# A change to a kernel

A Trainium2 kernel in Tile. Each change is traced through the code before it is run; then its result is given, and at the end why.

## The inputs

From the reference program:

~~~python
D_MODEL = 1024
BATCH = 1
SEQ = 1024
DEPTH = 1
GRID_W = 64
CTX_LEN = 256
N_HEADS = 8
HEAD_DIM = 64
ATTN_W = N_HEADS * HEAD_DIM
WIN_ROWS_MAX = 8
WIN_COLS = 16
FOURIER_GROUPS = 4
FOURIER_GROUP_DIM = 64
FOURIER_W = FOURIER_GROUPS * FOURIER_GROUP_DIM
CONV_W = 256
CONV_K = 31
N_BRANCHES = 3
NORM_EPS = 1e-6
IN_SIZES = (ATTN_W,) * 4 + (FOURIER_W,) * 2 + (CONV_W,) * 3 + (D_MODEL,) * N_BRANCHES
IN_W = sum(IN_SIZES)
kernel_name = 'hybrid_natten_fourier_conformer_prefix_block'
_drawn_inputs = setup_inputs
def setup_inputs(seed: int = 0) -> dict:
    key = jax.random.key(seed)
    ks = jax.random.split(key, 20)
    def nrm(k, shape, s):
        return jax.random.normal(k, shape, jnp.float32) * s
    return {
        'x': nrm(ks[0], (BATCH, SEQ, D_MODEL), 1.0),
        'c': nrm(ks[1], (BATCH, D_MODEL), 1.0),
        'ctx': nrm(ks[2], (BATCH, CTX_LEN, D_MODEL), 1.0),
        'c_ctx': nrm(ks[3], (D_MODEL,), 1.0),
        'w_mod': nrm(ks[4], (DEPTH, D_MODEL, 3 * D_MODEL), 0.5 * D_MODEL ** -0.5),
        'b_mod': nrm(ks[5], (DEPTH, 3 * D_MODEL), 0.01),
        'g_pre': 1.0 + nrm(ks[6], (DEPTH, D_MODEL), 0.02),
        'g_post': 1.0 + nrm(ks[7], (DEPTH, D_MODEL), 0.02),
        'w_in': nrm(ks[8], (DEPTH, D_MODEL, IN_W), D_MODEL ** -0.5),
        'rpb': nrm(ks[9], (DEPTH, N_HEADS, 2 * WIN_ROWS_MAX - 1, 2 * WIN_COLS - 1), 0.5),
        'w_four': nrm(ks[10], (DEPTH, FOURIER_W, FOURIER_W), FOURIER_W ** -0.5),
        'conv_dw': nrm(ks[11], (DEPTH, CONV_K, CONV_W), CONV_K ** -0.5),
        'conv_db': nrm(ks[12], (DEPTH, CONV_W), 0.01),
        'conv_ln_g': 1.0 + nrm(ks[13], (DEPTH, CONV_W), 0.02),
        'conv_ln_b': nrm(ks[14], (DEPTH, CONV_W), 0.01),
        'w_pw': nrm(ks[15], (DEPTH, CONV_W, CONV_W), CONV_W ** -0.5),
        'p_attn': nrm(ks[16], (DEPTH, ATTN_W, D_MODEL), ATTN_W ** -0.5),
        'p_four': nrm(ks[17], (DEPTH, FOURIER_W, D_MODEL), FOURIER_W ** -0.5),
        'p_conv': nrm(ks[18], (DEPTH, CONV_W, D_MODEL), CONV_W ** -0.5),
        'w_out': nrm(ks[19], (DEPTH, D_MODEL, D_MODEL), D_MODEL ** -0.5),
    }
def setup_inputs(seed=0):
    import zlib
    import numpy as np
    out = dict(_drawn_inputs(seed))
    spreads = {}
    factors = {'b_mod': 5.172,
     'g_pre': 6.523,
     'g_post': 25.982,
     'rpb': 5.323,
     'conv_db': 50.985,
     'conv_ln_g': 39.654,
     'conv_ln_b': 64.0}
    for name, (base, spread) in spreads.items():
        noise = np.random.default_rng([zlib.crc32(name.encode()), seed]).standard_normal(out[name].shape)
        drawn = base * np.exp(spread * noise) if base else spread * noise
        out[name] = jnp.asarray(drawn.astype(out[name].dtype))
    for name, factor in factors.items():
        out[name] = (out[name] * factor).astype(out[name].dtype)
    return out
~~~

## The kernel

This version passes the check below. Parts that the changes do not touch are left out, as marked.

~~~python
import math
from contextlib import ExitStack
import numpy as np
import concourse.bass as bass
import concourse.tile as tile
from concourse import mybir
from concourse._compat import with_exitstack
from concourse.masks import make_identity
F32 = mybir.dt.float32
F32R = mybir.dt.float32r
BF16 = mybir.dt.bfloat16
AF = mybir.ActivationFunctionType
ALU = mybir.AluOpType
PSUM = bass.MemoryType.PSUM
DRAM = bass.MemoryType.DRAM
P = 128
D = 1024
T = 1024
TC = 256
KT = D // P
EPS = 1e-6
NEG = -1.0e30
GW = 64
ROWS = T // GW
CONV_K = 31
PADL = CONV_K // 2
RPB_R0 = 5
RPB_ROWS = 26
RPB_PITCH = 32
# ... lines 30 to 32 left out
COL_BSH, COL_BSC, COL_GPRE, COL_C, COL_DB, COL_LG, COL_LB, COL_DW = 0, 8, 16, 24, 32, 34, 36, 38
NCOL = COL_DW + 2 * CONV_K
def dap(ap, offset, dims):
    return bass.AP(tensor=ap.tensor, offset=ap.offset + offset, ap=dims)
def f32(ap):
    return ap.bitcast(F32)
@with_exitstack
def block_kernel(ctx: ExitStack, tc: tile.TileContext, x, ctxt, cvec, cctx, wmodt, wgate,
                 rows2, cols, w_in, rpbp, w_four, w_pw, pst, w_out, masks, bdc, bds, dcos, dsin, out):
    nc = tc.nc
    pe, act, dve, pool, sp = nc.tensor, nc.scalar, nc.vector, nc.gpsimd, nc.sync
    def after(later, earlier):
        tc.add_manual_dep(later.ins, earlier.ins.name,
                          mybir.DependencyInfo(mybir.DependencyClass.NoSync, mybir.DependencyReason.DATA),
                          reason="issue order")
    def pools(stack, **kw):
        return stack.enter_context(tc.tile_pool(reuse_waits="tile", **kw))
    dpool = ctx.enter_context(tc.tile_pool(name="dpool", bufs=1, space=DRAM))
    vd = dpool.tile([T + TC, D], F32, name="vd")
    fcd = dpool.tile([8, P, T], F32, name="fcd")
    thd = dpool.tile([16, P, T], F32, name="thd")
    rsd = dpool.tile([1, T], F32, name="rsd")
    cst = ctx.enter_context(tc.tile_pool(name="cst", bufs=1))
    wp = ctx.enter_context(tc.tile_pool(name="wp", bufs=2))
    hstack = ctx.enter_context(ExitStack())
    hp = pools(hstack, name="hp", bufs=1)
    colt = cst.tile([P, NCOL], F32, name="colt")
    sp.dma_start(colt, cols)
    ident = cst.tile([P, P], F32, name="ident")
    make_identity(nc, ident)
    mhalf = cst.tile([P, 1], F32, name="mhalf")
    pool.memset(mhalf, -0.5)
    ones = cst.tile([P, P], F32, name="ones")
    pool.memset(ones, 1.0)
    hb = cst.tile([P, 4], F32, name="hb")
    dve.tensor_scalar(out=hb, in0=colt[:, COL_LG:COL_LG + 4], scalar1=0.5, scalar2=None, op0=ALU.mult)
    hh = [hp.tile([P, T], F32R, tag=f"hh{k}", name=f"hh{k}") for k in range(KT)]
    hl = [hp.tile([P, T], F32R, tag=f"hl{k}", name=f"hl{k}") for k in range(KT)]
    def split(src, hi, lo, lo_eng=None):
        return act.copy(hi, src), (lo_eng or pool).tensor_tensor(out=lo, in0=src, in1=f32(hi), op=ALU.subtract)
    wq = []
    held = []
    state = {"raw": 0, "spl": 0}
    def wreq(ap, k, n, parts=1):
        wq.append([ap, k, n, None, None, None, parts])
        return len(wq) - 1
    def emit_raw(i):
        while state["raw"] <= min(i, len(wq) - 1):
            e = wq[state["raw"]]
            t = wp.tile([P, e[1], e[2]], F32, tag="raw", bufs=2, name=f"raw{state['raw']}")
            sp.dma_start(t, e[0])
            e[3] = t
            state["raw"] += 1
    def emit_split(i):
        while state["spl"] <= min(i, len(wq) - 1):
# ... lines 88 to 93 left out
            e[4] = wp.tile([P, e[1], e[2]], F32R, tag="whi", name=f"whi{j}")
            e[5] = wp.tile([P, e[1], e[2]], F32R, tag="wlo", name=f"wlo{j}")
            for i in range(e[6]):
                ks = slice(i * e[1] // e[6], (i + 1) * e[1] // e[6])
                ops = split(e[3][:, ks], e[4][:, ks], e[5][:, ks])
                for op, prev in zip(ops, held):
                    after(op, prev)
            state["spl"] += 1
    def wget(i):
        emit_split(i)
        emit_raw(i + 1)
        emit_split(i + 1)
        emit_raw(i + 2)
        return wq[i][4], wq[i][5]
    def wcol(c0, parts=1):
        return wreq(w_in[:, c0:c0 + P].rearrange("(k p) c -> p k c", p=P), KT, P, parts)
    def mm3(ps, wh, wl, mh, ml, start, stop, **kw):
        pe.matmul(ps, wh, mh, start=start, stop=False, **kw)
        pe.matmul(ps, wh, ml, start=False, stop=False, **kw)
        pe.matmul(ps, wl, mh, start=False, stop=stop, **kw)
    def tokens_half(pm, wh, wl, half):
        ps = pm.tile([P, 512], F32, tag="m", name="ps")
        s = slice(half * 512, half * 512 + 512)
        for k in range(KT):
            mm3(ps, wh[:, k], wl[:, k], hh[k][:, s], hl[k][:, s], k == 0, k == KT - 1)
            if k % 2 == 1 and k < KT - 1:
                yield None
        yield ps
    def run(gen):
        ps = None
        for v in gen:
            if v is not None:
                ps = v
        return ps
# ... lines 128 to 133 left out
    def silu_row(src, tag):
        r = pz.tile([P, D], F32, tag="wmod", name=f"sr_{tag}", bufs=NB)[0:1]
        sp.dma_start(r, src)
        b = p0.tile([P, D], F32, name=f"sb_{tag}")
        for h in range(2):
            s = slice(h * 512, h * 512 + 512)
            ps = pst0.tile([P, 512], F32, tag="tp", name="ps")
            pe.matmul(ps, ones[0:1, :], r[:, s], start=True, stop=True)
            act.activation(b[:, s], ps, AF.Tanh, scale=0.5)
            dve.scalar_tensor_tensor(out=b[:, s], in0=b[:, s], scalar=1.0, in1=ps, op0=ALU.add, op1=ALU.mult)
        return b
    wts = {}
    def load_mod(kt):
        wts[kt] = []
        for s in range(2):
            t = pz.tile([P, D], F32, tag="wmod", name="wt", bufs=NB)
            sp.dma_start(t, wmodt[s * D + kt * P:s * D + (kt + 1) * P, :])
            wts[kt].append(t)
    def modulation(kt, row, av, sv):
        wt = wts[kt]
        jk = pz.tile([P, D], F32, tag="junk", name="jk", bufs=1)
        m = pz.tile([P, 1], F32, tag="mm", name="m")
# ... lines 156 to 164 left out
    def normed(src, i, pl, jp, jtag):
        xt = pl.tile([P, D], F32, name=f"x{i}")
        sp.dma_start(xt, src[i * P:(i + 1) * P, :])
        jk = jp.tile([P, D], F32, tag=jtag, name="sq", bufs=1)
        ss = pl.tile([P, 1], F32, tag="ss", name="ss", bufs=3)
        act.activation(jk, xt, AF.Square, accum_out=ss)
        ms = pl.tile([P, 1], F32, tag="ms", name="ms", bufs=3)
        dve.tensor_scalar(out=ms, in0=ss, scalar1=1.0 / D, scalar2=EPS, op0=ALU.mult, op1=ALU.add)
        rs = pl.tile([P, 1], F32, tag="rs", name="rs", bufs=3)
        pool.tensor_tensor(out=rs, in0=ms, in1=mhalf, op=ALU.pow)
        dve.tensor_scalar(out=xt, in0=xt, scalar1=rs, scalar2=None, op0=ALU.mult)
        return xt
    av = cst.tile([P, KT], F32, name="av")
    sv = cst.tile([P, KT], F32, name="sv")
    avc = cst.tile([P, KT], F32, name="avc")
    svc = cst.tile([P, KT], F32, name="svc")
    NB, LAG = 12, 3
# ... lines 182 to 187 left out
    c_ps = [[ps0.tile([P, 512], F32, name=f"c{c}_{h}") for h in range(2)] for c in range(3)]
    def w0_part(k):
        wr = pz.tile([P, 384], F32, tag="w0r", name="wr", bufs=3)
        sp.dma_start(wr, w_in[k * P:(k + 1) * P, CA0:CA0 + 384])
        w0[k] = [pz.tile([P, 384], F32R, tag=f"w0{x}", name=f"w0{x}", bufs=3) for x in "hl"]
        split(wr, *w0[k])
    def h_part(k, h):
        tp = pst0.tile([P, 512], F32, tag="tp", name="tp")
        for i in range(4):
            pe.transpose(tp[:, i * P:(i + 1) * P], xts[h * 4 + i][:, k * P:(k + 1) * P], ident)
        h32 = pz.tile([P, 512], F32, tag="h32", name="h32")
        s = slice(h * 512, h * 512 + 512)
        act.activation(h32, tp, AF.Identity, scale=av[:, k:k + 1], bias=sv[:, k:k + 1])
        return split(h32, hh[k][:, s], hl[k][:, s])
    def c_part(k, h):
        s = slice(h * 512, h * 512 + 512)
        for c in range(3):
            mm3(c_ps[c][h], w0[k][0][:, c * P:(c + 1) * P], w0[k][1][:, c * P:(c + 1) * P],
                hh[k][:, s], hl[k][:, s], k == 0, k == KT - 1)
# ... lines 207 to 210 left out
    for k in range(KT):
        if k + 1 < KT:
            load_mod(k + 1)
            w0_part(k + 1)
            mods.append(modulation(k + 1, crow, av, sv)[1])
        if k == 0:
            c_part(0, 0)
# ... lines 218 to 231 left out
    def wv(ch, kk):
        return wreq(w_in[kk * 512:(kk + 1) * 512, V0 + ch * 256:V0 + ch * 256 + 256]
                    .rearrange("(k p) c -> p k c", p=P), 4, 256, 2)
    def wdft(m, ch):
        return wreq(m[:, ch * 256:(ch + 1) * 256].rearrange("(k p) c -> p k c", p=P), 4, 256)
# ... lines 237 to 269 left out
    for b, d in [(1, 6)] + [(0, d) for d in range(0, 8, 2)]:
        pairs.append((b, d, [wcol((SA0, SF0)[b] + (d + i) * P, 0) for i in range(2)]))
    for d in range(8):
        i_p[d] = wreq(pst[:, d * P:(d + 1) * P].rearrange("(k p) c -> p k c", p=P), KT, P)
# ... lines 274 to 280 left out
    u = [cv.tile([P, T + CONV_K - 1], F32, name=f"u{c}") for c in range(2)]
    cacc = [cva.tile([P, T], F32, name=f"cacc{c}") for c in range(2)]
    for c in range(2):
        pool.memset(u[c][:, 0:PADL], 0.0)
        pool.memset(u[c][:, PADL + T:], 0.0)
    def glu(c, h, ca, cb):
        th = gt.tile([P, 512], F32, tag="gth", name="th")
        act.activation(th, cb, AF.Tanh, scale=0.5)
        s = slice(PADL + h * 512, PADL + h * 512 + 512)
        dve.scalar_tensor_tensor(out=u[c][:, s], in0=th, scalar=1.0, in1=ca, op0=ALU.add, op1=ALU.mult)
    dwt = cst.tile([P, 2 * CONV_K], F32, name="dwt")
    dve.tensor_scalar(out=dwt, in0=colt[:, COL_DW:COL_DW + 2 * CONV_K], scalar1=0.5, scalar2=None, op0=ALU.mult)
    def conv_gen(c):
        for k in range(CONV_K):
            w = dwt[:, c * CONV_K + k:c * CONV_K + k + 1]
            if k == 0:
                dve.tensor_scalar(out=cacc[c], in0=u[c][:, 0:T], scalar1=w,
                                  scalar2=colt[:, COL_DB + c:COL_DB + c + 1], op0=ALU.mult, op1=ALU.add)
            else:
                tc.keep_in_program_order(dve.scalar_tensor_tensor(
                    out=cacc[c], in0=u[c][:, k:k + T], scalar=w, in1=cacc[c], op0=ALU.mult, op1=ALU.add))
            yield
    for h in range(2):
        glu(0, h, c_ps[0][h], c_ps[2][h])
    ca1 = [cv.tile([P, 512], F32, name=f"ca1{h}") for h in range(2)]
# ... lines 306 to 308 left out
    def conv_all():
        for c in range(2):
            yield from conv_gen(c)
    conv = conv_all()
    def taps(n):
        for _ in range(n):
            next(conv, None)
# ... lines 316 to 318 left out
    held = []
    fx = ExitStack()
    kcp = pools(fx, name="kcp", bufs=1)
    kctx = [kcp.tile([P, 2, TC], F32R, name=f"kctx{p}") for p in range(4)]
    bx = ExitStack()
    hcp = pools(bx, name="hcp", bufs=1)
    ch_ = [hcp.tile([P, TC], F32R, name=f"ch{k}") for k in range(KT)]
    cl_ = [hcp.tile([P, TC], F32R, name=f"cl{k}") for k in range(KT)]
    yf = [hcp.tile([P, T], F32, name=f"yf{m}") for m in range(2)]
    fa = pools(bx, name="fa", bufs=1)
    uts = [fa.tile([P, T], F32, tag=f"fold{c}", name=f"ut{c}") for c in range(2)]
# ... lines 330 to 332 left out
    def put_k(dst, ps, s):
        for h_, (a, b) in enumerate(((0, 64), (64, 0))):
            act.activation(dst[a:a + 64, h_, s], ps[a:a + 64], AF.Copy, scale=0.125)
            dve.scalar_tensor_tensor(out=dst[b:b + 64, h_, s], in0=ps[a:a + 64], scalar=0.125,
                                     in1=f32(dst[a:a + 64, h_, s]), op0=ALU.mult, op1=ALU.subtract)
    def gate_tile(wi, pmx, tmp, pre, post):
        wh, wl = wget(wi)
        for h in range(2):
            for ps in tokens_half(pmx, wh, wl, h):
                if ps is None:
                    yield
            th = tmp.tile([P, 512], F32, tag="gth", name="th")
            act.activation(th, ps, AF.Tanh, scale=0.5)
            dve.scalar_tensor_tensor(out=th, in0=th, scalar=1.0, in1=ps, op0=ALU.add, op1=ALU.mult)
            s = slice(h * 512, h * 512 + 512)
            pool.tensor_tensor(out=post(s), in0=pre(s), in1=th, op=ALU.mult)
            yield
    def col_tile(wi, use):
        wh, wl = wget(wi)
        for h in range(2):
            for v in tokens_half(pm, wh, wl, h):
                if v is not None:
                    use(h, v)
                yield
    def value_part(ch, wi, tiles):
        wh, wl = wget(i_v[ch][wi])
        for t in range(10):
# ... lines 360 to 368 left out
            if wi == 1 and t % 2 == 1:
                for i in range(2):
                    vs = hb2["p"].tile([P, 2, 4, 64], F32R, tag="vs", name="vs")
                    psv = tiles[t // 2][:, i].rearrange("p (a b c) -> p a b c", a=2, b=2)
                    act.copy(vs[:, :, 0:4:3], psv)
                    dve.tensor_tensor(out=vs[:, :, 1:3], in0=psv, in1=f32(vs[:, :, 0:4:3]), op=ALU.subtract)
                    sp.dma_start(vd[(t - 1 + i) * P:(t + i) * P, ch * 512:(ch + 1) * 512],
                                 f32(vs.rearrange("p a b c -> p (a b c)")))
    def context_keys(p):
        wh, wl = wget(i_kc[p])
        ps = pm.tile([P, 256], F32, tag="m", name="ps")
        for k in range(KT):
            mm3(ps, wh[:, k], wl[:, k], ch_[k], cl_[k], k == 0, k == KT - 1)
            if k == 3:
                yield
        put_k(kctx[p], ps, slice(0, TC))
        yield
    def dft_part(ch, i, eo):
        wh, wl = wget(i_dft[ch][i])
        eo.append(pm.tile([P, 2, 256], F32, tag="m", name="eo"))
# ... lines 389 to 395 left out
        for m in range(2):
            pse, pso = eo[0][:, m], eo[1][:, m]
            es = b2.tile([P, 256], F32, tag="es", name="es")
            act.activation(es[:, 0:256:2], pse[:, 0:256:2], AF.Identity, bias=edge[m][:, 0:1])
            act.activation(es[:, 1:256:2], pse[:, 1:256:2], AF.Identity, bias=edge[m][:, 2:3])
            b = ch * 256
            dve.tensor_tensor(out=yf[m][:, b:b + 256], in0=es, in1=pso, op=ALU.subtract)
            if ch == 0:
                dve.tensor_tensor(out=yf[m][:, T - 1:T - 256:-1], in0=es[:, 1:], in1=pso[:, 1:], op=ALU.add)
            else:
                dve.tensor_tensor(out=yf[m][:, T - 256:T - 512:-1], in0=es, in1=pso, op=ALU.add)
                pool.tensor_copy(yf[m][:, 512:513], edge[m][:, 1:2])
    def put_th(row):
        def use(h, v):
            th = gt.tile([P, 512], F32, tag="gth", name="th")
            act.activation(th, v, AF.Tanh, scale=0.5)
            sp.dma_start(thd[row][:, h * 512:h * 512 + 512], th)
        return use
    hb2 = {}
    def main_b():
        for c in range(2):
            yield from col_tile(i_uf[c], lambda h, v: act.copy(uts[c][:, h * 512:h * 512 + 512], v))
        yield from col_tile(i_cb1, lambda h, v: glu(1, h, ca1[h], v))
        for ch in range(2):
            tiles = [pm.tile([P, 2, 256], F32, tag="m", name="ps") for _ in range(5)]
# ... lines 421 to 430 left out
        for m in range(2):
            yield from gate_tile(i_gf[m], pm, gt, lambda s: yf[m][:, s], lambda s: yf[m][:, s])
            sp.dma_start(fcd[4 + m], yf[m])
    main = main_b()
    tap = {"rate": 0.0, "acc": 0.0}
    def adv(n):
        for _ in range(n):
            next(main, None)
            tap["acc"] += tap["rate"]
            while tap["acc"] >= 1.0:
                tap["acc"] -= 1.0
                taps(1)
# ... lines 443 to 447 left out
    for k in range(KT):
        adv(1)
        tp = pt_.tile([P, 256], F32, tag="t", name="tp")
        for i in range(2):
            pe.transpose(tp[:, i * P:(i + 1) * P], cts[i][:, k * P:(k + 1) * P], ident)
        h32 = cz.tile([P, 256], F32, tag="h32", name="h32")
        act.activation(h32, tp, AF.Identity, scale=avc[:, k:k + 1], bias=svc[:, k:k + 1])
        split(h32, ch_[k], cl_[k])
    cxs.close()
    tap["rate"] = 0.7
# ... lines 458 to 461 left out
    def half_load(src, shape, tag, bp, b2, rtag=None):
        r = b2.tile(shape, F32, tag=rtag or f"cr{tag}", name=f"r_{tag}", bufs=2 if rtag else 1)
        sp.dma_start(r, src)
        hi = bp.tile(shape, F32R, name=f"h_{tag}")
        lo = bp.tile(shape, F32R, name=f"l_{tag}")
        split(r, hi, lo)
        return hi, lo
    wfh, wfl = half_load(w_four.rearrange("(k p) c -> p k c", p=P), [P, 2, 256], "wf", bp, b2)
    bch, bcl = half_load(bdc, [P, P], "bc", bp, b2)
    bsh, bsl = half_load(bds, [P, P], "bs", bp, b2)
    ef, of, alt = [], [], []
    def fold(c):
        ut = uts[c]
        e32 = b2.tile([P, 512], F32, tag="e32", name="e32", bufs=1)
        o32 = b2.tile([P, 512], F32, tag="o32", name="o32", bufs=1)
        rev = ut[:, T - 1:512:-1]
        dve.tensor_tensor(out=e32[:, 1:], in0=ut[:, 1:512], in1=rev, op=ALU.add)
        dve.tensor_tensor(out=o32[:, 1:], in0=ut[:, 1:512], in1=rev, op=ALU.subtract)
        pool.tensor_copy(e32[:, 0:1], ut[:, 0:1])
        pool.memset(o32[:, 0:1], 0.0)
        eh, el = bp.tile([P, 512], F32R, name=f"eh{c}"), bp.tile([P, 512], F32R, name=f"el{c}")
        oh, ol = bp.tile([P, 512], F32R, name=f"oh{c}"), bp.tile([P, 512], F32R, name=f"ol{c}")
        split(e32, eh, el)
        split(o32, oh, ol)
        ef.append((eh, el))
        of.append((oh, ol))
    def fold_alt(c):
        ut = uts[c]
        df = b2.tile([P, 512], F32, tag="e32", name="df", bufs=1)
        a32 = b2.tile([P, 2], F32, tag="a32", name="a32")
        pool.tensor_copy(a32[:, 0:1], ut[:, 512:513])
        dve.tensor_tensor(out=df, in0=ut[:, 0:T:2], in1=ut[:, 1:T:2], op=ALU.subtract)
        dve.tensor_reduce(out=a32[:, 1:2], in_=df, axis=mybir.AxisListType.X, op=ALU.add)
        ah, al = bp.tile([P, 2], F32R, name=f"ah{c}"), bp.tile([P, 2], F32R, name=f"al{c}")
        split(a32, ah, al)
        alt.append((ah, al))
    fold(0)
    adv(2)
# ... lines 500 to 502 left out
    for si, (bh_, bl_) in enumerate(((bch, bcl), (bsh, bsl))):
        for k in range(2):
            ps = pt_.tile([P, 256], F32, tag="t", name="ps")
            mm3(ps, bh_, bl_, wfh[:, k], wfl[:, k], True, True)
            hi = fa.tile([P, 256], F32R, name=f"wch{si}{k}")
            lo = fa.tile([P, 256], F32R, name=f"wcl{si}{k}")
            split(ps, hi, lo, dve)
            wch[si][k] = (hi, lo)
            adv(2)
    ae = []
    for si, (f, nm) in enumerate(((ef, "a"), (of, "b"))):
        fh = fa.tile([P, 4, 256], F32R, tag="fold0" if si else "foldbh", name=f"{nm}h")
        fl = fa.tile([P, 4, 256], F32R, tag="fold1" if si else "foldbl", name=f"{nm}l")
        for n in range(4):
            ps = pt_.tile([P, 256], F32, tag="t", name="ps")
            for k in range(2):
                mm3(ps, f[k][0][:, n * P:(n + 1) * P], f[k][1][:, n * P:(n + 1) * P],
                    wch[si][k][0], wch[si][k][1], k == 0, k == 1)
            split(ps, fh[:, n], fl[:, n], dve)
            if si == 0 and n > 1:
                fold_alt(n - 2)
            adv(2)
        ae.append((fh, fl))
    edge = []
    for m in range(2):
        ps = pt_.tile([P, 2], F32, tag="t", name="ps")
# ... lines 529 to 531 left out
        ed = bp.tile([P, 3], F32, name=f"ed{m}")
        act.copy(ed[:, 0:2], ps)
        act.activation(ed[:, 2:3], ps[:, 0:1], AF.Copy, scale=-1.0)
        edge.append(ed)
        adv(2)
    for _ in main:
# ... lines 538 to 546 left out
    at = ExitStack()
# ... lines 548 to 553 left out
    WJ = (24, 32, 32, 24)
    CJ = (0, 8, 24, 40)
    MJ = (0, 1, 1, 2)
    mk = a1.tile([P, 6, 384], BF16, name="mk")
    pool.dma_start(mk, masks)
    kv = {}
    def k_tile(p):
        kst = a1.tile([P, 2, T], F32R, tag="kst", name="kst", bufs=2)
        wh, wl = wget(i_k[p])
        for h in range(2):
            for v in tokens_half(pm, wh, wl, h):
                if v is not None:
                    put_k(kst, v, slice(h * 512, h * 512 + 512))
                yield
        kv[p] = [kst, [], None]
    def q_tile(p):
        wh, wl = wget(i_q[p])
        for h in range(2):
            qd = a1.tile([P, 2, 2, 4, P], F32R, tag="qd", name="qd", bufs=3)
            for v in tokens_half(pm, wh, wl, h):
# ... lines 574 to 576 left out
                for h_, (a, b) in enumerate(((0, 64), (64, 0))):
                    src = v[a:a + 64].rearrange("p (r j c) -> p j r c", r=8, j=4)
                    def dst(q0, hl_):
                        return qd[q0:q0 + 64, hl_, h_, :, ::-1].rearrange("p j (r c) -> p j r c", r=8)
                    act.copy(dst(a, 0), src)
                    act.copy(dst(b, 0), src)
                    dve.tensor_tensor(out=dst(a, 1), in0=src, in1=f32(dst(a, 0)), op=ALU.subtract)
                    dve.tensor_tensor(out=dst(b, 1), in0=src, in1=f32(dst(a, 0)), op=ALU.subtract)
                yield
            kv[p][1].append(qd)
        vc = a1.tile([P, 2, 256], F32R, tag="vc", name="vc", bufs=2)
        sp.dma_start(f32(vc), vd[T:T + TC, p * 256:(p + 1) * 256].rearrange("(b p) e -> p b e", p=P))
# ... lines 589 to 592 left out
    def main_l():
        yield from k_tile(0)
        yield from q_tile(0)
        yield from col_tile(i_s[3][1], put_th(11))
        for m in range(2):
            yield from gate_tile(i_gc[m], pm, gt, lambda s: yc[m][:, s], lambda s: yc[m][:, s])
            sp.dma_start(fcd[6 + m], yc[m])
        yield from k_tile(1)
# ... lines 601 to 605 left out
    o32_ = bp.tile([P, P], F32, name="o32_")
    pool.memset(o32_, 1.0 / 256.0)
    omat = bp.tile([P, P], F32R, name="omat")
    act.copy(omat, o32_)
    yc = [bp.tile([P, T], F32, name=f"yc{m}") for m in range(2)]
    vs8 = bp.tile([P, 8], F32, name="vs8")
    halves = [slice(h * 512, h * 512 + 512) for h in range(2)]
    def split_ln(src):
        hi = b2.tile([P, 512], F32R, tag="lnh", name="hi", bufs=4)
        lo = b2.tile([P, 512], F32R, tag="lnl", name="lo", bufs=4)
        split(src, hi, lo)
        return hi, lo
    cs = [[split_ln(cacc[c][:, s]) for c in range(2)] for s in halves]
    sqs = [[], []]
    for h, s in enumerate(halves):
        adv(2)
        mean = pt_.tile([P, 512], F32, tag="sw", name="mean")
# ... lines 623 to 625 left out
        for c in range(2):
            dve.tensor_tensor(out=cacc[c][:, s], in0=cacc[c][:, s], in1=mean, op=ALU.subtract)
            t = b2.tile([P, 512], F32, tag="lnq", name="t")
            act.activation(t, cacc[c][:, s], AF.Square)
            sqs[h].append(split_ln(t))
    for h in range(2):
        adv(4)
        pv_ = psc.tile([P, 4, 2], F32, tag="sc", name="pv_")
# ... lines 634 to 639 left out
    rs8 = bp.tile([P, 8], F32, name="rs8")
    pool.tensor_tensor(out=rs8, in0=vs8, in1=mhalf[:, 0:1].to_broadcast([P, 8]), op=ALU.pow)
    sp.dma_start(rsd.rearrange("o (t p) -> p (o t)", p=P), rs8)
    rsb = bp.tile([P, T], F32, name="rsb")
# ... lines 644 to 646 left out
    for h, s in enumerate(halves):
        zz.append([])
        for c in range(2):
            z = cacc[c][:, s]
            dve.tensor_tensor(out=z, in0=z, in1=rsb[:, s], op=ALU.mult)
            th = b2.tile([P, 512], F32, tag="lnt", name="th")
            act.activation(th, z, AF.Tanh, scale=hb[:, c:c + 1], bias=hb[:, 2 + c:3 + c])
            dve.tensor_scalar(out=z, in0=z, scalar1=colt[:, COL_LG + c:COL_LG + c + 1],
                              scalar2=colt[:, COL_LB + c:COL_LB + c + 1], op0=ALU.mult, op1=ALU.add)
            dve.scalar_tensor_tensor(out=z, in0=th, scalar=1.0, in1=z, op0=ALU.add, op1=ALU.mult)
            zz[h].append(split_ln(z))
    for h, s in enumerate(halves):
        adv(4)
        for m in range(2):
            ms = slice(m * P, (m + 1) * P)
            ps = psw.tile([P, 512], F32, tag="sw", name="ps")
# ... lines 663 to 665 left out
    for _ in main:
# ... lines 667 to 671 left out
    attn = [aop.tile([P, T], F32, tag="attn", name="attn0", bufs=2)]
    a2 = pools(at, name="a2", bufs=2)
    def s_tile(d):
        wh, wl = wget(i_s[d][2])
        for h in range(2):
            for v in tokens_half(pm, wh, wl, h):
                if v is not None:
                    th = a2.tile([P, 512], F32, tag="gth", name="th")
                    act.activation(th, v, AF.Tanh, scale=0.5)
                    sp.dma_start(thd[d][:, h * 512:h * 512 + 512], th)
                yield
    th3 = []
    def ga_tile(p):
        if p == 3:
            wh, wl = wget(i_ga[p])
            for h in range(2):
# ... lines 688 to 690 left out
                th = a2.tile([P, 512], F32, tag="th3", name="th3")
                act.activation(th, ps, AF.Tanh, scale=0.5)
                dve.scalar_tensor_tensor(out=th, in0=th, scalar=1.0, in1=ps, op0=ALU.add, op1=ALU.mult)
                th3.append(th)
                yield
            return
        yield from gate_tile(i_ga[p], pm, a2, lambda s: attn[p][:, s], lambda s: attn[p][:, s])
        sp.dma_start(fcd[p], attn[p])
    FILL = {"k": k_tile, "q": q_tile, "s": s_tile, "g": ga_tile}
    raws = {}
    def bias_base(p, a):
        for h_ in range(2):
            for ty, dc in ((0, 0), (1, -8)):
                t = a1.tile([P, 12, 32], F32, tag="braw", name="braw", bufs=5)
                dr = 0 if a == 0 else -4
                off = (2 * p + h_) * RPB_ROWS * RPB_PITCH + (RPB_R0 + dr) * RPB_PITCH + dc
                sp.dma_start(t.rearrange("p a b -> p (a b)"),
                             dap(rpbp, off, [[RPB_PITCH, 8], [1, 16], [1, 384]]))
                raws[(p, a, h_, ty)] = t
    live = {}
    def scores(p, a, j, h_):
        kst, qds, vc = kv[p]
        W, C = WJ[j], CJ[j]
        n = 12 * W
        r0 = 4 * a
        if h_ == 0:
            vt = a2.tile([P, 3, 256], F32R, tag="vt", name="vt", bufs=2)
# ... lines 718 to 722 left out
            live["sc"] = psc.tile([P, 2, 256], F32, tag="sc", name="pcs")
        pcs = live["sc"][:, h_]
        bias = a2.tile([P, 12, W], F32, tag="bias", name="bias")
        m_ = a * 3 + MJ[j]
        pool.tensor_tensor(out=bias, in0=raws[(p, a, h_, 0 if j == 0 else 1)][:, :, 0:W],
                           in1=mk[:, m_, 0:n].rearrange("p (r w) -> p r w", w=W), op=ALU.add)
        pw_ = psw.tile([P, n], F32, tag="sw", name="pw_")
# ... lines 730 to 736 left out
        mx = a2.tile([P, 2], F32, tag="mx", name="mx", bufs=3)
        dve.tensor_reduce(out=mx[:, 0:1], in_=pcs, axis=mybir.AxisListType.X, op=ALU.max)
        sb_ = a2.tile([P, n], F32, tag="sb", name="sb_")
        dve.tensor_tensor_reduce(out=sb_, in0=pw_, in1=bias.rearrange("p r w -> p (r w)"), scale=1.0,
                                 scalar=mx[:, 0:1], op0=ALU.add, op1=ALU.max, accum_out=mx[:, 1:2])
        nm = a2.tile([P, 1], F32, tag="nm", name="nm", bufs=3)
        dve.tensor_scalar(out=nm, in0=mx[:, 1:2], scalar1=-1.0, scalar2=None, op0=ALU.mult)
        pr = a2.tile([P, n + TC], F32, tag="pr", name="pr", bufs=3)
        sums = a2.tile([P, 2], F32, tag="sums", name="sums", bufs=3)
        act.activation(pr[:, n:n + TC], pcs, AF.Exp, bias=nm, accum_out=sums[:, 1:2])
        act.activation(pr[:, 0:n], sb_, AF.Exp, bias=nm, accum_out=sums[:, 0:1])
        rc = a2.tile([P, 1], F32, tag="rc", name="rc", bufs=3)
        dve.tensor_tensor(out=rc, in0=sums[:, 0:1], in1=sums[:, 1:2], op=ALU.add)
        dve.reciprocal(rc, rc)
        dve.tensor_scalar(out=pr, in0=pr, scalar1=rc, scalar2=None, op0=ALU.mult)
        live["pr", p, a, j, h_] = pr
    def turn(p, a, j, h_):
        W = WJ[j]
        n, kw = 12 * W, 4 * W
        pr = live.pop(("pr", p, a, j, h_))
        tp = ppt.tile([P, 8, P], F32, tag="tp", name="tp")
# ... lines 758 to 760 left out
        pt = a2.tile([P, 5, 2, P], F32R, tag="pt", name="pt")
        for (q, b0, b1) in (((P, 0, 5),) if W == 32 else ((kw, 0, 3), (P, 3, 5))):
            act.copy(pt[0:q, b0:b1, 0], tp[0:q, b0:b1])
            dve.tensor_tensor(out=pt[0:q, b0:b1, 1], in0=tp[0:q, b0:b1], in1=f32(pt[0:q, b0:b1, 0]),
                              op=ALU.subtract)
        live["pt", p, a, j, h_] = pt
    def weighted(p, a, j, h_):
# ... lines 768 to 770 left out
        if h_ == 0:
            live["pv"] = ppv.tile([P, 2, 2, P], F32, tag="pv", name="pv")
            live["t"] = (a2.tile([P, 256], F32, tag="pvs", name="s_"), a2.tile([P, 256], F32, tag="pvt", name="t_"))
# ... lines 774 to 784 left out
        dst = attn[p].rearrange("p (r c) -> p r c", c=GW)[:, 8 * a:8 * a + 8, 16 * j:16 * j + 16]
        pool.tensor_tensor(out=dst, in0=t_[:, 0:P][:, ::-1].rearrange("p (r c) -> p r c", c=16),
                           in1=t_[:, P:2 * P][:, ::-1].rearrange("p (r c) -> p r c", c=16), op=ALU.add)
    bias_base(0, 0)
    def fill_pair(p):
        for what in plan[p]:
            yield from FILL[what[0]](int(what[1]))
    units = [(p, a, j, h_) for p in range(4) for a in range(2) for j in range(4) for h_ in range(2)]
    cur, left = iter(()), 0
    for i, (p, a, j, h_) in enumerate(units):
        n = i % 16
        if n == 0:
            for _ in cur:
                pass
            cur, left = fill_pair(p), 8 * len(plan[p])
            if p > 0:
                attn.append(aop.tile([P, T], F32, tag="attn", name=f"attn{p}", bufs=2))
        if j == 0 and h_ == 0:
            nx = (p, 1) if a == 0 else (p + 1, 0)
            if nx[0] < 4:
                bias_base(*nx)
        share = -(-left // (16 - n))
        left -= share
        def fill(m):
            for _ in range(m):
                next(cur, None)
        scores(p, a, j, h_)
        fill(share // 2)
        if i >= 2:
            weighted(*units[i - 2])
        if i >= 1:
            turn(*units[i - 1])
        fill(share - share // 2)
    for _ in cur:
        pass
    last = s_tile(7)
    next(last)
    weighted(*units[-2])
    turn(*units[-1])
    for _ in range(3):
        next(last)
    weighted(*units[-1])
    for h in range(2):
        s = slice(h * 512, h * 512 + 512)
        pool.tensor_tensor(out=attn[3][:, s], in0=attn[3][:, s], in1=th3[h], op=ALU.mult)
    sp.dma_start(fcd[3], attn[3])
    for _ in last:
        pass
    at.close()
    fx.close()
    ao_stack.close()
    ms_ = ExitStack()
    mp = pools(ms_, name="mp", bufs=1, side="right")
    mg = [mp.tile([P, T], F32, name=f"mg{d}") for d in range(8)]
    ds = ExitStack()
    gp = pools(ds, name="gp", bufs=1)
    d2 = pools(ds, name="d2", bufs=10)
    pm = pools(ds, name="pmd", bufs=8, space=PSUM)
    def tmp(name):
        return d2.tile([P, 512], F32, tag="tmp", name=name)
    def slot(i, name):
        return gp.tile([P, T], F32R, tag=f"g{i}", name=name)
    H = (slice(0, 512), slice(512, 1024))
    tsum = {n: [slot(4 * i + j, f"t{n}{j}") for j in range(4)] for i, n in enumerate((2, 3, 4))}
    bop = {(1, 1): [(hh[k][:, H[0]], hl[k][:, H[0]]) for k in range(4)],
           (2, 1): [(hh[4 + k][:, H[0]], hl[4 + k][:, H[0]]) for k in range(4)],
           (2, 2): [(hh[4 + k][:, H[1]], hl[4 + k][:, H[1]]) for k in range(4)],
           1: [(hh[k][:, H[1]], hl[k][:, H[1]]) for k in range(4)]}
    for n in (2, 3, 4):
        bop[n] = [(tsum[n][k // 2][:, H[k % 2]], tsum[n][2 + k // 2][:, H[k % 2]]) for k in range(4)]
    def h_sums(k):
        (b11, l11), (b12, l12), (b21, l21), (b22, l22) = (
            [f32(v) for v in bop[i][k]] for i in ((1, 1), 1, (2, 1), (2, 2)))
        t1, t2, t3 = tmp("t1"), tmp("t2"), tmp("t3")
        def chain(eng, t, steps):
            for i0, i1, o in steps:
                eng.tensor_tensor(out=t, in0=i0, in1=i1, op=o)
        chain(dve, t1, ((b12, b11, ALU.subtract), (t1, l12, ALU.add), (t1, l11, ALU.subtract)))
        chain(pool, t3, ((b22, b12, ALU.subtract), (t3, l22, ALU.add), (t3, l12, ALU.subtract)))
        chain(dve, t2, ((b22, t1, ALU.subtract), (t2, l22, ALU.add)))
        split(t2, *bop[2][k], dve)
        def late():
            split(t3, *bop[3][k], dve)
            chain(pool, t2, ((b21, t2, ALU.subtract), (t2, l21, ALU.add)))
        return late, lambda: split(t2, *bop[4][k], dve), lambda: split(t1, *bop[1][k], dve)
    ops = {}
    def wtile(nm):
        return [wp.tile([P, KT, P], F32R, tag=t, name=nm) for t in ("whi", "wlo")]
    def put(n, name, src, hl_, j):
        dst = [v[:, 4 * j:4 * j + 4] for v in hl_]
        split(src, *dst, dve)
        ops[n, name] = dst
    def blocks(n):
        r0, r1 = (wq[i][3] for i in pairs[n][2])
        return r0[:, 0:4], r0[:, 4:8], r1[:, 0:4], r1[:, 4:8]
    def prep_a(n):
        emit_raw(pairs[n][2][1])
        a11, a12, _, _ = blocks(n)
        c0 = wtile(f"c0{n}")
        put(n, "a11", a11, c0, 0)
        put(n, "a12", a12, c0, 1)
    def wsum(i0, i1, op, name, eng):
        t = tmp(name).rearrange("p (k c) -> p k c", k=4)
        eng.tensor_tensor(out=t, in0=i0, in1=i1, op=op)
        return t
    def prep_b(n):
        a11, a12, a21, a22 = blocks(n)
        s1 = wsum(a21, a22, ALU.add, "s1", pool if n else dve)
        s2 = wsum(s1, a11, ALU.subtract, "s2", pool if n else dve)
        c1 = [slot(12 + i, f"c1{n}").rearrange("p (k c) -> p k c", k=8) for i in range(2)]
        put(n, "s1", s1, c1, 0)
        put(n, "s2", s2, c1, 1)
        ops[n] = s2
    def prep_c(n):
        a11, a12, a21, _ = blocks(n)
        s3 = wsum(a11, a21, ALU.subtract, "s3", pool if n else dve)
        s4 = wsum(a12, ops[n], ALU.subtract, "s4", pool if n else dve)
        c2 = wtile(f"c2{n}")
        put(n, "s3", s3, c2, 0)
        put(n, "s4", s4, c2, 1)
    def prep_d(n):
        c3 = slot(14, f"c3{n}").rearrange("p (k c) -> p k c", k=8)
        c3 = c3[:, 0:4], c3[:, 4:8]
        put(n, "a22", blocks(n)[3], c3, 0)
        emit_raw(pairs[n][2][1] + 2)
    def product(ps, n, a, b, start):
        ah, al = ops[n, a]
        for k in range(4):
            mm3(ps, ah[:, k], al[:, k], *bop[b][k], start and k == 0, k == 3, skip_group_check=True)
    def bank(name):
        return pm.tile([P, 512], F32, tag="m", name=name)
    def snap(ps, eng, name):
        t = tmp(name)
        if eng is act:
            act.copy(t, ps)
        else:
            dve.tensor_copy(t, ps)
        return t
    def emit_th(row, h, src):
        th = tmp("th")
        act.activation(th, src, AF.Tanh, scale=0.5)
        sp.dma_start(row[:, H[h]], th)
    def emit_gate(n, i, h, src):
        b, d, _ = pairs[n]
        s = H[h]
        if b == 0:
            act.activation(mg[d + i][:, s], src, AF.Tanh, scale=0.5)
        else:
            emit_th(thd[8 + d + i], h, src)
    def add(eng, a, b, name):
        t = tmp(name)
        eng.tensor_tensor(out=t, in0=a, in1=b, op=ALU.add)
        return t
    px = {}
    def step(n, what):
        if what == "p1":
            px[n, "x"] = bank("x")
            product(px[n, "x"], n, "a11", (1, 1), True)
            px[n, "s1"] = snap(px[n, "x"], act, "s1")
        elif what == "p2":
            y = bank("y")
            product(y, n, "a12", (2, 1), True)
            emit_gate(n, 0, 0, add(dve, px[n, "s1"], y, "c11"))
        elif what == "p5":
            px[n, "z"] = bank("z")
            product(px[n, "z"], n, "s1", 1, True)
            px[n, "s5"] = snap(px[n, "z"], act, "s5")
        elif what == "p6":
            product(px[n, "x"], n, "s2", 2, False)
            px[n, "s2"] = snap(px[n, "x"], dve, "u2")
        elif what == "p7":
            product(px[n, "x"], n, "s3", 3, False)
            u3 = snap(px[n, "x"], dve, "u3")
            emit_gate(n, 1, 1, add(pool, u3, px[n, "s5"], "c22"))
        elif what == "p3":
            product(px[n, "z"], n, "s4", (2, 2), False)
            emit_gate(n, 0, 1, add(dve, px[n, "s2"], px[n, "z"], "c12"))
        elif what == "p3z":
            px[n, "y3"] = bank("y3")
            product(px[n, "y3"], n, "s4", (2, 2), True)
        elif what == "p3e":
            v = add(pool, px[n, "s2"], px[n, "s5"], "u4")
            emit_gate(n, 0, 1, add(dve, v, px[n, "y3"], "c12"))
        elif what == "p4":
            product(px[n, "x"], n, "a22", 4, False)
            emit_gate(n, 1, 0, px[n, "x"])
    allman = ExitStack()
    allman.enter_context(tc.manual_schedule(engines={
        mybir.EngineType.PE, mybir.EngineType.Activation, mybir.EngineType.DVE, mybir.EngineType.Pool}))
    def reg(i, h):
        emit_th(thd[12 + i], h, run(tokens_half(pm, *wf[i], h)))
    wf = [wget(w) for w in i_f]
    sums = [h_sums(0)]
    reg(0, 1)
    sums.append(h_sums(1))
    sums[0][0]()
    reg(1, 1)
    sums.append(h_sums(2))
    sums[1][0]()
    sums[0][1]()
    sums[0][2]()
    reg(0, 0)
    prep_a(0)
    sums.append(h_sums(3))
    sums[1][2]()
    sums[2][0]()
    sums[1][1]()
    sums[2][2]()
    reg(1, 0)
    sums[3][2]()
    prep_b(0)
    prep_c(0)
    sums[3][0]()
    sums[2][1]()
    prep_d(0)
    sums[3][1]()
    order = [0, 1, 2, 3, 4, 5, 6, 7, 8, 9, 10, 11, 12, 13, 14, 15]
    gh, gl = [], []
    def stack_in(k):
        gh.append(slot(order[2 * k], f"gh{k}"))
        gl.append(slot(order[2 * k + 1], f"gl{k}"))
        for s in H:
            t = tmp("gin")
            sp.dma_start(t, fcd[k][:, s])
            split(t, gh[k][:, s], gl[k][:, s], dve)
    NP = len(pairs)
    def go(n, *what):
        for w in what:
            step(n, w)
    go(0, "p1", "p2", "p3z")
    prep_a(1)
    go(0, "p5", "p6")
    go(1, "p1")
    prep_b(1)
    go(0, "p7", "p3e")
    prep_c(1)
    go(1, "p2")
    go(0, "p4")
    prep_d(1)
    for n in range(1, NP):
        more = n + 1 < NP
        if n > 1:
            go(n, "p1", "p2")
        if more:
            prep_a(n + 1)
        else:
            emit_split(i_p[0])
        go(n, "p6", "p5")
        if more:
            prep_b(n + 1)
        go(n, "p7")
        if not more:
            stack_in(0)
            stack_in(1)
        go(n, "p3")
        if more:
            prep_c(n + 1)
        else:
            stack_in(2)
            stack_in(3)
        go(n, "p4")
        if more:
            prep_d(n + 1)
    for k in range(4, 8):
        stack_in(k)
    mh = [hp.tile([P, T], F32R, tag=f"hh{k}", name=f"mh{k}") for k in range(KT)]
    ml = [hp.tile([P, T], F32R, tag=f"hl{k}", name=f"ml{k}") for k in range(KT)]
    def project(d):
        wh, wl = wget(i_p[d])
        th = {}
        for h in range(2):
            for b in (1, 2):
                th[b, h] = tmp("th")
                sp.dma_start(th[b, h], thd[d + 8 * (b == 1)][:, H[h]])
        for h in range(2):
            s = H[h]
            th[0, h] = mg[d][:, s]
            for b, (k0, k1) in enumerate(((0, 4), (4, 6), (6, 8))):
                ps = bank("ps")
                for k in range(k0, k1):
                    mm3(ps, wh[:, k], wl[:, k], gh[k][:, s], gl[k][:, s], k == k0, k == k1 - 1)
                t = th[b, h]
                dve.scalar_tensor_tensor(out=t, in0=t, scalar=1.0, in1=ps, op0=ALU.add, op1=ALU.mult)
                if b > 0:
                    pool.tensor_tensor(out=mg[d][:, s], in0=mg[d][:, s], in1=t, op=ALU.add)
            done.append((d, s))
            if len(done) > 1:
                split_merged()
    def split_merged():
        d, s = done.pop(0)
        split(mg[d][:, s], mh[d][:, s], ml[d][:, s], dve)
    done = []
    for d in range(8):
        project(d)
    split_merged()
    allman.close()
    ds.close()
    fs = ExitStack()
    op = pools(fs, name="op", bufs=1)
    o2 = pools(fs, name="o2", bufs=2)
    pso = pools(fs, name="pso", bufs=1, space=PSUM)
    p1 = [pso.tile([P, 512], F32, name=f"po{t}") for t in range(8)]
    woh = op.tile([P, KT, 512], F32R, name="woh")
    wol = op.tile([P, KT, 512], F32R, name="wol")
    for k in range(KT):
# ... lines 1090 to 1093 left out
        r = o2.tile([P, 512], F32, tag="wor", name="r")
        sp.dma_start(r, w_out[k * P:(k + 1) * P, 512:1024])
        split(r, woh[:, k], wol[:, k], dve)
    csil = cst.tile([P, KT], F32, name="csil")
    cth = cst.tile([P, KT], F32, name="cth")
    act.activation(cth, colt[:, COL_C:COL_C + KT], AF.Tanh, scale=0.5)
    dve.scalar_tensor_tensor(out=csil, in0=cth, scalar=1.0, in1=colt[:, COL_C:COL_C + KT], op0=ALU.add, op1=ALU.mult)
    gacc = op.tile([P, D], F32, name="gacc")
    for k in range(KT):
        gw = o2.tile([P, D], F32, tag="xo", name="gw")
# ... lines 1104 to 1109 left out
    for i in range(2):
        t = o2.tile([P, D], F32, tag="xo", name="grow")
        sp.dma_start(t, dap(rows2, i * D, [[0, P], [1, D]]))
        grow.append(t)
    ggb = op.tile([P, D], F32, name="ggb")
    ys, s1 = [], []
    for t in range(8):
        y = op.tile([P, 512], F32, name=f"y{t}")
        dve.tensor_copy(y, p1[t])
        sq = o2.tile([P, 512], F32, tag="osq", name="sq")
        ss = o2.tile([P, 2], F32, name=f"ss{t}", bufs=1)
        act.activation(sq, y, AF.Square, accum_out=ss[:, 0:1])
        ys.append(y)
        s1.append(ss)
    for h in range(2):
        s = slice(h * 512, h * 512 + 512)
        ps = pso.tile([P, 512], F32, name=f"po{6 + h}")
        pe.matmul(ps, ones, gacc[:, s], start=True, stop=True)
        dve.scalar_tensor_tensor(out=ggb[:, s], in0=ps, scalar=0.5, in1=grow[0][:, s], op0=ALU.mult, op1=ALU.add)
        pool.tensor_tensor(out=ggb[:, s], in0=ggb[:, s], in1=grow[1][:, s], op=ALU.mult)
    for t in range(8):
        pool.tensor_tensor(out=ys[t], in0=ys[t], in1=ggb[:, 0:512], op=ALU.mult)
    for t in range(8):
        ts_ = slice(t * P, (t + 1) * P)
        xt = o2.tile([P, D], F32, tag="xo", name="xt")
        sp.dma_start(xt, x[ts_, :])
        ps = pso.tile([P, 512], F32, name=f"po{t}")
        for k in range(KT):
            mm3(ps, mh[k][:, ts_], ml[k][:, ts_], woh[:, k], wol[:, k], k == 0, k == KT - 1)
        sq = o2.tile([P, 512], F32, tag="osq", name="sq")
        act.activation(sq, ps, AF.Square, accum_out=s1[t][:, 1:2])
        v = o2.tile([P, 1], F32, tag="ov", name="v")
        dve.tensor_tensor(out=v, in0=s1[t][:, 0:1], in1=s1[t][:, 1:2], op=ALU.add)
        dve.tensor_scalar(out=v, in0=v, scalar1=1.0 / D, scalar2=16.0 * EPS, op0=ALU.mult, op1=ALU.add)
        rs = o2.tile([P, 1], F32, tag="or", name="rs")
        pool.tensor_tensor(out=rs, in0=v, in1=mhalf, op=ALU.pow)
        yg = o2.tile([P, 512], F32, tag="yg", name="yg")
        dve.tensor_tensor(out=yg, in0=ps, in1=ggb[:, 512:], op=ALU.mult)
        o = o2.tile([P, D], F32, tag="oo", name="o")
# ... lines 1149 to 1155 left out
def _masks():
    m = np.full((P, 6, 384), NEG, np.float32)
    for a in range(2):
        for jt, (j, W, C) in enumerate(((0, 24, 0), (1, 32, 8), (3, 24, 40))):
            v = m[:, a * 3 + jt, :12 * W].reshape(8, 16, 12, W)
            for r in range(8):
                rs = min(max(8 * a + r - 4, 0), ROWS - 8) - 4 * a
                for c in range(16):
                    cs = min(max(16 * j + c - 8, 0), GW - 16) - C
                    v[7 - r, 15 - c, rs:rs + 8, cs:cs + 16] = 0.0
    return m
def _constants():
    n = np.arange(512)
    ph = 2.0 * np.pi * ((n[:, None] * n[None, :]) % 1024) / 1024.0
    d = np.arange(64)
    pd = 2.0 * np.pi * ((d[:, None] * d[None, :]) % 64) / 64.0
    bc, bs = np.zeros((P, P)), np.zeros((P, P))
    for i in range(2):
        s = slice(64 * i, 64 * i + 64)
        bc[s, s], bs[s, s] = np.cos(pd) / 256.0, np.sin(pd) / 256.0
    return [a.astype(np.float32) for a in (bc, bs, np.cos(ph), np.sin(ph))]
def kernel(**inputs):
# ... lines 1178 to 1180 left out
    def col(v, n):
        return v.reshape(n, P).T
# ... lines 1183 to 1200 left out
    for name, a in arrays.items():
        a = np.ascontiguousarray(a)
        feed[f"in_{name}_dram"] = a
        aps.append(nc.dram_tensor(f"in_{name}_dram", a.shape, mybir.dt.from_np(a.dtype), kind="ExternalInput").ap())
    o = nc.dram_tensor("out_0_dram", (T, D), F32, kind="ExternalOutput").ap()
# ... lines 1206 to 1210 left out
~~~

## The check

Each version is built for the chip and then run in the instruction-level simulator with its race detector on. The run must end, and the outputs must be finite and agree with the reference within bounds. A version can fail by a data race, a semaphore race, a deadlock, NaN or inf, wrong values, a read of memory that it has not written, or a refusal by the build. The simulator fills memory that was never written with NaN and refuses most reads of bytes that still belong to an earlier tile. Tile gives a tile its slot at its first write; tiles of one tag take their slots in the order in which the code first writes them, while other ready work may be reordered; a deadlock over slots is found when the kernel is built.

## Change 1, to the kernel above

~~~diff
--- before.py
+++ after.py
@@ -838,7 +838,7 @@
     mg = [mp.tile([P, T], F32, name=f"mg{d}") for d in range(8)]
     ds = ExitStack()
     gp = pools(ds, name="gp", bufs=1)
-    d2 = pools(ds, name="d2", bufs=10)
+    d2 = pools(ds, name="d2", bufs=8)
     pm = pools(ds, name="pmd", bufs=8, space=PSUM)
     def tmp(name):
         return d2.tile([P, 512], F32, tag="tmp", name=name)
@@ -852,21 +852,27 @@
            1: [(hh[k][:, H[1]], hl[k][:, H[1]]) for k in range(4)]}
     for n in (2, 3, 4):
         bop[n] = [(tsum[n][k // 2][:, H[k % 2]], tsum[n][2 + k // 2][:, H[k % 2]]) for k in range(4)]
+    ts = {}
+    def chain(eng, t, steps):
+        for i0, i1, o in steps:
+            eng.tensor_tensor(out=t, in0=i0, in1=i1, op=o)
+    def parts(k):
+        return [[f32(v) for v in bop[i][k]] for i in ((1, 1), 1, (2, 1), (2, 2))]
     def h_sums(k):
-        (b11, l11), (b12, l12), (b21, l21), (b22, l22) = (
-            [f32(v) for v in bop[i][k]] for i in ((1, 1), 1, (2, 1), (2, 2)))
-        t1, t2, t3 = tmp("t1"), tmp("t2"), tmp("t3")
-        def chain(eng, t, steps):
-            for i0, i1, o in steps:
-                eng.tensor_tensor(out=t, in0=i0, in1=i1, op=o)
+        (b11, l11), (b12, l12), _, (b22, l22) = parts(k)
+        for n in (1, 2, 3):
+            ts[n, k] = tmp(f"t{n}")
+        t1, t2, t3 = (ts[n, k] for n in (1, 2, 3))
         chain(dve, t1, ((b12, b11, ALU.subtract), (t1, l12, ALU.add), (t1, l11, ALU.subtract)))
         chain(pool, t3, ((b22, b12, ALU.subtract), (t3, l22, ALU.add), (t3, l12, ALU.subtract)))
         chain(dve, t2, ((b22, t1, ALU.subtract), (t2, l22, ALU.add)))
-        split(t2, *bop[2][k], dve)
-        def late():
-            split(t3, *bop[3][k], dve)
-            chain(pool, t2, ((b21, t2, ALU.subtract), (t2, l21, ALU.add)))
-        return late, lambda: split(t2, *bop[4][k], dve), lambda: split(t1, *bop[1][k], dve)
+    def h_last(k):
+        b21, l21 = parts(k)[2]
+        t2 = ts[4, k] = ts[2, k]
+        chain(pool, t2, ((b21, t2, ALU.subtract), (t2, l21, ALU.add)))
+    def h_split(n, *ks):
+        for k in ks:
+            split(ts[n, k], *bop[n][k], dve)
     ops = {}
     def wtile(nm):
         return [wp.tile([P, KT, P], F32R, tag=t, name=nm) for t in ("whi", "wlo")]
@@ -921,7 +927,7 @@
             dve.tensor_copy(t, ps)
         return t
     def emit_th(row, h, src):
-        th = tmp("th")
+        th = d2.tile([P, 512], F32, tag="th", name="th", bufs=2)
         act.activation(th, src, AF.Tanh, scale=0.5)
         sp.dma_start(row[:, H[h]], th)
     def emit_gate(n, i, h, src):
@@ -973,31 +979,34 @@
         mybir.EngineType.PE, mybir.EngineType.Activation, mybir.EngineType.DVE, mybir.EngineType.Pool}))
     def reg(i, h):
         emit_th(thd[12 + i], h, run(tokens_half(pm, *wf[i], h)))
+    h_sums(0)
     wf = [wget(w) for w in i_f]
-    sums = [h_sums(0)]
+    h_sums(1)
+    h_split(2, 0)
     reg(0, 1)
-    sums.append(h_sums(1))
-    sums[0][0]()
+    h_sums(2)
+    h_split(2, 1)
+    h_split(3, 0)
     reg(1, 1)
-    sums.append(h_sums(2))
-    sums[1][0]()
-    sums[0][1]()
-    sums[0][2]()
+    h_split(1, 0, 1)
+    h_last(0)
+    h_sums(3)
+    h_split(1, 2)
+    h_split(2, 2)
     reg(0, 0)
     prep_a(0)
-    sums.append(h_sums(3))
-    sums[1][2]()
-    sums[2][0]()
-    sums[1][1]()
-    sums[2][2]()
+    h_split(1, 3)
+    h_split(2, 3)
+    h_split(3, 1)
     reg(1, 0)
-    sums[3][2]()
     prep_b(0)
     prep_c(0)
-    sums[3][0]()
-    sums[2][1]()
+    h_last(1)
+    h_last(2)
+    h_last(3)
+    h_split(3, 2, 3)
     prep_d(0)
-    sums[3][1]()
+    h_split(4, 0, 1, 2, 3)
     order = [0, 1, 2, 3, 4, 5, 6, 7, 8, 9, 10, 11, 12, 13, 14, 15]
     gh, gl = [], []
     def stack_in(k):
~~~

### Trace

1. The diff in its order.
- Pool `d2`: `bufs=10` becomes `bufs=8`. Tag `tmp`, tiles [P,512] F32 (2 KiB per partition).
- `h_sums(k)` loses its returned closures. Its tiles go into the dict `ts[n, k]`. New `chain`, `parts`, `h_last(k)` (updates t2 in place on Pool) and `h_split(n, *ks)` (ACT copy plus DVE subtract into `bop[n][k]`).
- `emit_th`: its tile leaves tag `tmp` for tag `th`, `bufs=2`.
- The opening of the manual schedule: `h_sums(0)` now precedes `wget`, and the splits, last sums, `reg` and `prep_*` calls are interleaved anew.

2. Space. Before: 10 x 2 KiB = 20 KiB for `tmp`. After: 8 x 2 KiB plus 2 x 2 KiB for `th` = 20 KiB. The total is unchanged, so no refusal for space comes from here.

3. Do the new names resolve? `ts`, `chain` and `parts` are defined before the first `h_sums(0)`. `ts[1..3, k]` are set in `h_sums(k)`, and `ts[4, k] = ts[2, k]` in `h_last(k)`. `h_split(4, 0, 1, 2, 3)` follows `h_last(0)` to `h_last(3)`. Splits of n=1 cover k=0,1 then 2 then 3; n=2 covers 0,1,2,3 one by one; n=3 covers 0, 1, then 2,3. Each (n, k) pair is split once, after its tile is made. The names hold.

4. Are sources overwritten too early? `bop[1][k]` is `hh[k][:, H[1]], hl[k][:, H[1]]`, which is b12/l12. Its readers are the t1 and t3 chains of `h_sums(k)`, and `reg(0, 1)` and `reg(1, 1)` through `tokens_half(..., 1)`. `h_split(1, 0, 1)` stands after `reg(1, 1)`, and after `h_sums(0)` and `h_sums(1)`. `h_split(1, 2)` follows `h_sums(2)`, and `h_split(1, 3)` follows `h_sums(3)`. The later `reg(i, 0)` read half 0 only. No source is lost.

5. Is t2 altered before its first split? `h_last(k)` writes t2 in place. `h_split(2, 0)` precedes `h_last(0)`; `h_split(2, 1)`, `(2, 2)` and `(2, 3)` all precede `h_last(1)`, `(2)` and `(3)`. b21/l21 is half 0 of `hh[4 + k]` and `hl[4 + k]`, and no printed line writes it in this stretch. The arithmetic is that of the old closures.

6. Operand legality: `chain(pool, ...)` works on SBUF only, and the splits pass `dve` with SBUF sources. Engines and memories are those of the old closures, and SBUF is open to both.

7. Do 8 `tmp` slots carry the new order? Inside `tc.manual_schedule(engines={PE, Activation, DVE, Pool})` these engines keep the code's order. Live tiles counted at first writes:
- `h_sums(0)`: t1_0, t3_0, t2_0. Live 3.
- `h_sums(1)`: t1_1, t3_1, t2_1. Live 6.
- `h_split(2, 0)` reads t2_0, but `h_last(0)` and `h_split(4, ...)` still need it. Live 6.
- `reg(0, 1)` uses tag `th`. Live 6.
- `h_sums(2)`: t1_2 takes slot 7 and t3_2 slot 8. Then `chain(dve, t2, ((b22, t1, ALU.subtract), ...))` makes the first write of t2_2, the ninth tile.

8. Can any of the eight have been released by then? Last accesses:
- t1_0, t1_1: `h_split(1, 0, 1)`, after `reg(1, 1)`.
- t3_0: `h_split(3, 0)`, two calls after `h_sums(2)`.
- t3_1: `h_split(3, 1)`, after `prep_a(0)`.
- t2_0, t2_1: `h_split(4, 0, 1, 2, 3)`, at the end.
- t1_2: read by this very t2 chain and later by `h_split(1, 2)`.
- t3_2: `h_split(3, 2, 3)`.

None is free. The earliest candidate is t3_0, whose last access is the DVE subtract of `split(ts[3, 0], ..., dve)`. That subtract stands behind the t2_2 write on the same DVE stream. The t2_2 write needs the slot, and the slot needs the subtract, which is a cycle.

9. Could an earlier-ready split be pulled ahead? Outside a manual schedule it could, since t3_0 is already computed. DVE is in the listed engine set, so its order is the code's. The other seven also end behind this point on DVE.

10. Cross-check with the old code at 10 slots. Before `h_sums(2)`, `sums[0][0]()` had already split t3_0. Live then were t1_0, t2_0, t1_1, t2_1, t3_1 (5), plus 3 new, making 8, plus at most two `th`. That fits 10. The new order keeps t3_0 across `h_sums(2)`, so its peak is 9 even without `th`.

11. Later places, supposing the first were passed.
- At `h_sums(3)`: `h_split(3, 0)` and `h_split(1, 0, 1)` have freed t3_0, t1_0 and t1_1. t2_0, t2_1, t3_1, t1_2, t2_2 and t3_2 remain (6). Three more make 9, again on the t2_3 write. `h_split(1, 2)` comes only afterwards.
- At `prep_c(0)`: t2_0 to t2_3, t3_2, t3_3 and s2 are live (7). `s3` is the eighth. `s4` is written before `put(n, "s3", ...)` and reads `ops[n]`, which is s2, so it is a ninth. The freeing `h_last`/`h_split` calls come after `prep_c(0)`.

So the opening exceeds 8 in three places.

12. The `th` tag: each tile gets a tanh and one DMA out on SP. The third write waits for the first DMA, which needs nothing later, so no cycle arises. In `project`, four `tmp("th")` per d are live, with up to four more prefetched for the next d; this fits 8.

13. Lines of `emit_split` are left out. They concern `wp` tiles and do not enter the `tmp` count.

14. Weighing. Values, names, space and overwrites all close. The ninth `tmp` tile at `h_sums(2)` has no slot, and every release it could use lies behind it on in-order DVE. It is met first and on every schedule that the manual block allows. The forecast is a slot deadlock, found when the kernel is built. The only doubt is how strictly the builder keeps the manual order.

Verdict before the run: it deadlocks (chance of passing: 3 in 100).

### Result

The version deadlocked.

~~~text
DeadlockException: Deadlock detected!
Tile raw47_7288 (needed by I-7289, InstDMACopy from kernel.py::83) is waiting for a slot of tag 'raw' of pool 'wp' (bufs=2); all of that tag's slots are held by raw45_7078, raw46_7080.
Tile t2_7124 (needed by I-7132, InstTensorTensor from kernel.py::858) is waiting for a slot of tag 'tmp' of pool 'd2' (bufs=8); all of that tag's slots are held by t1_7063, t1_7082, t1_7123, t2_7064, t2_7083, t3_7065, t3_7084, t3_7125.
If the tiles on a line above must be live at the same time, raise bufs= for their tag or give some of them another tag.
  line 1215, in kernel: with tile.TileContext(nc) as tc:
~~~

## Trying a fix

Steps 7, 8 and 11 found it. The message's `t2_7124` is step 7's ninth `tmp` tile, with eight slots held; `raw47_7288` is a later load, likely held back behind that stop. Repair needs one slot freed before each of step 11's three peaks, with `bufs=8` kept.

~~~diff
--- before.py
+++ after.py
@@ -985,12 +985,11 @@
     h_split(2, 0)
     reg(0, 1)
+    h_split(3, 0)
     h_sums(2)
     h_split(2, 1)
-    h_split(3, 0)
     reg(1, 1)
-    h_split(1, 0, 1)
+    h_split(1, 0, 1, 2)
     h_last(0)
     h_sums(3)
-    h_split(1, 2)
     h_split(2, 2)
     reg(0, 0)
@@ -1001,9 +1000,9 @@
     reg(1, 0)
     prep_b(0)
+    h_split(3, 2, 3)
     prep_c(0)
     h_last(1)
     h_last(2)
     h_last(3)
-    h_split(3, 2, 3)
     prep_d(0)
     h_split(4, 0, 1, 2, 3)
~~~

`h_sums(2)` and `h_sums(3)` now each start with five live tiles and reach eight. `prep_b(0)` also reaches eight, and `prep_c(0)` seven. The moved t1_2 split overwrites half 1 only after `h_sums(2)` and `reg(1, 1)` have read it. The pair steps peak at six. Space is unchanged. The risk is that three counts sit exactly at the limit, and that left-out lines hold another wait; the exact recount outweighs this. Chance of passing: 90 in 100.

The patched version passed the check.

The pass confirms that the reordered splits free slots in time; it does not prove each of the three moves alone, and the patched version was not run on a chip. The patch cures the fault: `bufs=8` and the `th` tag stay. It gives up part of the change's interleaving, since four splits, shifted in three moves, now precede work they once followed. That `raw47_7288` was only held back was a guess, which the pass bears out.

## Why change 1 failed

A tile takes its slot at its first write, and the slot comes free only after the last use of the tile that holds it. Inside `tc.manual_schedule` the listed engines keep the code's order, so a release that stands later on the writing engine cannot help. The check text gives the rule of the first write, and both runs agree with the rules of the release and of the manual order. Before the change, ten slots and the split of k=0's t3 before `h_sums(2)` protected these lines.

On a chip. The build stops while the instructions are being ordered, so no program exists and nothing reaches a chip.

The trace in hindsight. The forecast was right, and steps 7 and 8 decided it. Step 11's two further excesses recount correctly: 6 + 3 = 9 at `h_sums(3)`, and 6 sums plus s2, s3 and s4 = 9 in `prep_c(0)`. They were not run alone, and the patched version has neither: its counts there are eight and seven. The result settles step 14's doubt about the manual order: the builder did not move the releasing split forward. Step 13 set aside left-out `emit_split` lines, and the `tmp` count did not rest on them; the wait on tag `raw` went away with no edit to the `wp` tiles.

To carry over. When a change cuts `bufs` or reorders first writes or last uses inside a manual schedule, count the live tiles of the tag at each first write. Where the count exceeds `bufs`, check that some release does not itself wait for that write; the release may stand on another engine or be a DMA.
